# A change to a kernel

A Trainium2 kernel in raw Bass. Each change is traced through the code before it is run; then its result is given, and at the end why.

## The inputs

From the reference program:

~~~python
D_MODEL = 1024
BATCH = 1
SEQ = 1024
DEPTH = 1
HG_HEADS = 8
HG_KEY = 128
HG_VAL = D_MODEL // HG_HEADS
HG_FDIM = HG_HEADS * HG_KEY
HG_VDIM = HG_HEADS * HG_VAL
HG_CHUNK = 64
ATT_GROUPS = ((128, 1), (512, 4), (2048, 16))
N_GROUPS = 3
ATT_HEADS = 8
ATT_HEAD_DIM = 64
ATT_DIM = ATT_HEADS * ATT_HEAD_DIM
ROPE_THETA = 10000.0
N_BRANCH = 2
NORM_EPS = 1e-6
IN_SIZES = (HG_FDIM, HG_FDIM, HG_VDIM, HG_VDIM, 3 * N_GROUPS * ATT_DIM, ATT_DIM, N_BRANCH * D_MODEL)
IN_COLS = HG_FDIM * 2 + HG_VDIM * 2 + 3 * N_GROUPS * ATT_DIM + ATT_DIM + N_BRANCH * D_MODEL
IN_SPLITS = (HG_FDIM, 2 * HG_FDIM, 2 * HG_FDIM + HG_VDIM, 2 * HG_FDIM + 2 * HG_VDIM,
             2 * HG_FDIM + 2 * HG_VDIM + 3 * N_GROUPS * ATT_DIM,
             2 * HG_FDIM + 2 * HG_VDIM + 3 * N_GROUPS * ATT_DIM + ATT_DIM)
kernel_name = "hybrid_hgrn2_dilated_attn_gated_merge"
_drawn_inputs = setup_inputs
def setup_inputs(seed: int = 0) -> dict:
    key = jax.random.key(seed)
    ks = jax.random.split(key, 12)
    x = jax.random.normal(ks[0], (BATCH, SEQ, D_MODEL), jnp.float32)
    offsets = jax.random.randint(ks[1], (BATCH, 1), 0, 4096, dtype=jnp.int32)
    positions = offsets + jnp.arange(SEQ, dtype=jnp.int32)[None, :]
    norm_w = 1.0 + 0.02 * jax.random.normal(ks[2], (DEPTH, D_MODEL), jnp.float32)
    w_in = jax.random.normal(ks[3], (DEPTH, D_MODEL, IN_COLS), jnp.float32) * D_MODEL ** -0.5
    lb_logits = 0.5 * jax.random.normal(ks[4], (DEPTH + 1, HG_FDIM), jnp.float32)
    hgrn_norm_w = 1.0 + 0.02 * jax.random.normal(ks[5], (DEPTH, HG_VAL), jnp.float32)
    w_branch_a = jax.random.normal(ks[6], (DEPTH, HG_VDIM, D_MODEL), jnp.float32) * HG_VDIM ** -0.5
    w_branch_b = jax.random.normal(ks[7], (DEPTH, ATT_DIM, D_MODEL), jnp.float32) * ATT_DIM ** -0.5
    w_out = jax.random.normal(ks[8], (DEPTH, D_MODEL, D_MODEL), jnp.float32) * D_MODEL ** -0.5
    final_norm_w = 1.0 + 0.02 * jax.random.normal(ks[9], (D_MODEL,), jnp.float32)
    return {"x": x, "positions": positions, "norm_w": norm_w, "w_in": w_in, "lb_logits": lb_logits,
            "hgrn_norm_w": hgrn_norm_w, "w_branch_a": w_branch_a, "w_branch_b": w_branch_b,
            "w_out": w_out, "final_norm_w": final_norm_w}
def setup_inputs(seed=0):
    import zlib
    import numpy as np
    out = dict(_drawn_inputs(seed))
    spreads = {}
    factors = {'norm_w': 5.93, 'lb_logits': 3.166, 'hgrn_norm_w': 23.616, 'final_norm_w': 8.113}
    for name, (base, spread) in spreads.items():
        noise = np.random.default_rng([zlib.crc32(name.encode()), seed]).standard_normal(out[name].shape)
        drawn = base * np.exp(spread * noise) if base else spread * noise
        out[name] = __import__('jax').numpy.asarray(drawn.astype(out[name].dtype))
    for name, factor in factors.items():
        out[name] = (out[name] * factor).astype(out[name].dtype)
    return out
~~~

## The kernel

This version passes the check below. Parts that the changes do not touch are left out, as marked.

~~~python
import numpy as np
from contextlib import ExitStack
import concourse.bass as bass
from concourse import mybir
P = 128
D_MODEL = 1024
SEQ = 1024
KT = D_MODEL // P
HEADS = 8
NB = SEQ // P
HALF = SEQ // 2
GROUPS = 3
DILATIONS = (1, 4, 16)
PAIRS = 4
EDIM = 64
HG_CHUNKS = 6
# ... lines 17 to 22 left out
NEG = -1e30
ROPE_THETA = 10000.0
TINY = 2.0 ** -64
def chunk_columns():
    hq, hf, hi, hg = (n * D_MODEL for n in range(4))
# ... lines 28 to 31 left out
    cols = []
# ... lines 33 to 40 left out
def shape_constants():
    s = np.arange(P)[:, None]
    level = np.zeros((2 + len(LEVELS[2:]), P, P), np.float32)
    c = np.arange(64)[None, :]
    level[0] = np.tile((s == 2 * c) | (s == 2 * c + 1), (1, 2))
    level[1] = np.tile(s == 2 * c, (1, 2))
    for j, span in enumerate(LEVELS[2:]):
        t = (c // span) * 2 * span + span + c % span
        level[j + 2] = np.tile((t // (2 * span) == s // (2 * span)) & (s % (2 * span) < span), (1, 2))
    i = np.arange(P)[None, :]
# ... lines 51 to 70 stand in the diff
    u8, i32 = mybir.dt.uint8, mybir.dt.int32
    ACT = mybir.ActivationFunctionType
    ALU = mybir.AluOpType
    ctx = ExitStack()
    with ctx:
        sem = lambda name: ctx.enter_context(nc.semaphore(name))
        top = [0]
        def place(name, shape, dt=f32):
            n = int(np.prod(shape[1:])) * {f32: 4, f32r: 4, i32: 4, bf16: 2, u8: 1}[dt]
            t = nc.alloc_sbuf_tensor_at(name, shape, dt, offset=top[0])
            top[0] += (n + 31) // 32 * 32
            assert top[0] <= nc.sbuf_usable_end // 32 * 32, (name, top[0])
            return t
        top[0] = (nc.sbuf_base + 31) // 32 * 32
        ident = place("ident", [P, P])
        col = place("col", [P, 4])
        norm_w = place("norm_w", [P, KT])
        w_stage = [place(f"w_stage{s}", [P, KT, P]) for s in range(2)]
        w_hi_at = top[0]
        w_hi = [place(f"w_hi{s}", [P, KT, P], f32r) for s in range(2)]
        w_lo = [place(f"w_lo{s}", [P, KT, P], f32r) for s in range(2)]
        top[0] = w_hi_at
# ... lines 93 to 110 stand in the diff
        level_mask = place("level_mask", [P, 6, HALF], u8)
        reset = place("reset", [P, SEQ])
# ... lines 113 to 118 left out
        lf = place("lf", [P, SEQ])
# ... lines 120 to 122 left out
        vv = place("vv", [P, NB, P])
        gg = place("gg", [P, SEQ])
# ... lines 125 to 138 left out
        sq_at = top[0]
        o_rs = place("o_rs", [P, SEQ])
        o_a = place("o_a", [P, SEQ])
        top[0] = sq_at
        sq_lo = place("sq_lo", [P, SEQ], f32r)
        sq_hi = place("sq_hi", [P, SEQ], f32r)
        gate = [place(f"gate{s}", [P, SEQ]) for s in range(2)]
# ... lines 146 to 179 stand in the diff
        ob_lo = place("ob_lo", [P, PAIRS, SEQ], f32r)
        mg_hi = place("mg_hi", [P, KT, SEQ], f32r)
# ... lines 182 to 189 stand in the diff
        br_in = [cos_t, sin_t, zz[0], zz[1]]
        top[0] = phase_base
        yy = place("yy", [P, NB, D_MODEL])
        fnw = part
        z_ps = [ctx.enter_context(nc.psum_tensor(f"z_ps{s}", [P, HALF], f32)) for s in range(2)]
        pa, pb, pc = (ctx.enter_context(nc.psum_tensor(n, [P, 2, HALF], f32)) for n in ("pa", "pb", "pc"))
# ... lines 196 to 201 stand in the diff
        x_loaded = [sem(f"x_loaded{t}") for t in range(NB)]
        ss_act, ss_dve, rms_done, rs_done, xn_done = (sem(n) for n in ("ss_act", "ss_dve", "rms_done", "rs_done", "xn_done"))
# ... lines 204 to 206 left out
        z_made = [sem(f"z_made{s}") for s in range(2)]
        z_taken = [sem(f"z_taken{s}") for s in range(2)]
        mask_done = sem("mask_done")
# ... lines 210 to 217 left out
        ors_done, on_done, oa_done = sem("ors_done"), sem("on_done"), sem("oa_done")
        sq_lo_done, oa_stored = sem("sq_lo_done"), sem("oa_stored")
# ... lines 220 to 227 stand in the diff
        st_made, pt_done, pu_made = sem("st_made"), sem("pt_done"), sem("pu_made")
        ob_taken = sem("ob_taken")
        den_ln, den_done, den_ag, ob_done, ob_stored = sem("den_ln"), sem("den_done"), sem("den_ag"), sem("ob_done"), sem("ob_stored")
# ... lines 231 to 242 left out
        first = lambda i: isinstance(i, int) and i == 0
        def value(eng, v):
            return v if isinstance(v, int) else eng.to_reg(v)
        UNITS = [(g, h, m) for g in range(GROUPS) for h in range(2) for m in range(4 if g < 2 else 2)]
        N_UNITS = len(UNITS)
        UNIT_SLOTS = {1: (0,), 2: (1, 2, 3), 3: (4, 5), 4: (6, 7), 5: (8, 9), 6: (10, 11), 7: (12, 13), 8: (14, 15),
                      9: (16, 17), 10: (18, 19)}
        SUM_AFTER = [1, 3, 5, 7, 9, 11, 13, 15, 16, 17, 18, 19]
# ... lines 251 to 258 stand in the diff
        N_MAX = 2 * GROUPS * NB
        max_count = lambda u: 2 * u if u <= 16 else 32 + 4 * (u - 16)
        def branch_tiles(n):
            return slice(0, HEADS) if n % 2 == 0 else slice(PAIRS * (n // 2 % 2), PAIRS * (n // 2 % 2 + 1))
        def out_stage(c):
            return out_stages[c if c < 6 else c - 6][:]
        max_bank = lambda g, m: pc if (g, m) == (2, 1) else pa
# ... lines 266 to 282 left out
        def _(sp):
# ... lines 284 to 290 left out
            for s, src in ((ident, "c_ident"), (norm_w, "norm_w")):
                sp.dma_start(s[:], d[src]).then_inc(const_in, 16)
# ... lines 293 to 298 left out
            sp.dma_start(pos_in[:].bitcast(i32), d["positions"].to_broadcast([P, SEQ])).then_inc(pos_loaded, 16)
# ... lines 300 to 308 stand in the diff
                        n = i * HG_CHUNKS + c
                        split = value(sp, n + 1)
                        sp.wait_ge(const_in, 32)
                        sp.wait_ge(w_lo_done, split)
                        sp.dma_start(w_stage[c % 2][:], d["w_in"][bass.ds(n + 2, 1)].rearrange("a p k c -> (a p) k c")).then_inc(w_loaded[c % 2], 16)
                    if prev and c == 1:
                        taken = value(sp, i * HG_CHUNKS)
# ... lines 316 to 323 left out
                    if cur and c == 5:
                        taken = value(sp, i * HG_CHUNKS + 5)
# ... lines 326 to 332 left out
            def load_stage(n, s):
                if isinstance(n, int) and n >= N_IN:
# ... lines 335 to 338 left out
                        src = d["w_out"][n - 16]
                    sp.dma_start(w_stage[s][:, 0:src.shape[1], :], src).then_inc(w_loaded[s], 16)
                else:
                    sp.dma_start(w_stage[s][:], d["w_in"][bass.ds(n, 1)].rearrange("a p k c -> (a p) k c")).then_inc(w_loaded[s], 16)
            def attention(i, prev, cur):
                for c in range(AT_CHUNKS):
                    n = N_HG + i * AT_CHUNKS + c
                    if cur:
                        split = value(sp, n + 1)
                        sp.wait_ge(const_in, 32)
                        sp.wait_ge(w_lo_done, split)
                        load_stage(n + 2, c % 2)
                    if first(i) and c == 1:
                        for s in range(2):
                            sp.wait_ge(z_taken[s], N_HG)
                        sp.dma_start(gate_d[1, HEADS - 1], gate[1][:]).then_inc(gate_stored[1], 16)
                        sp.wait_ge(lvl_made, N_UNIT_HG * HEADS)
# ... lines 356 to 361 stand in the diff
                            for s in range(2):
                                sp.wait_ge(gate_stored[s], 16 * HEADS)
# ... lines 364 to 386 stand in the diff
                        sp.wait_ge(ob_done, done)
                        sp.dma_start(o_b_d[bass.ds(i - 1, 1)].rearrange("a p t -> (a p) t"), o_b[:]).then_inc(ob_stored, 16)
            attention(0, False, True)
            with sp.Fori(1, PAIRS - 1) as i:
                attention(i, True, True)
            attention(PAIRS - 1, True, True)
            sp.wait_ge(rope_sum, 6 * PAIRS)
            for t in range(N_BR - 1):
                if t >= 4:
                    sp.wait_ge(br_lo_done, t - 3)
                src = o_a_d[t] if t < HEADS else o_b_d[t - HEADS]
                sp.dma_start(br_in[t % 4][:], src).then_inc(br_loaded[t % 4], 16)
            for j in range(KT):
                n = N_IN + 2 * j
# ... lines 401 to 430 left out
        @block.gpsimd
# ... lines 432 to 468 stand in the diff
                k, hf = u % KT, u // KT
# ... lines 470 to 508 left out
            def level_product(i, j):
# ... lines 510 to 518 left out
                if j == 0:
                    for c in range(NB):
                        q_side = qq[:, P * c:P * c + P].rearrange("p (n two) -> p n two", two=2)[:, :, 1]
# ... lines 522 to 586 left out
            def maxima(i, g, m, h):
                u = 2 * (g * 4 + m) + h
                if max_bank(g, m) is pc:
                    if not first(i):
                        pe.wait_ge(ob_taken, i * N_SUMS)
                elif u >= 2:
                    pe.wait_ge(mx_taken, i * N_MAX + max_count(u - 1))
# ... lines 594 to 608 stand in the diff
            def scores_t(i, u):
# ... lines 610 to 644 stand in the diff
                pe.wait_ge(pt_done, (i - 1) * N_UNITS + u + 1)
                made = (i - 1) * N_SUMS
                for blk, at, n in unit_keys(g, m):
                    for q in range(n):
                        bank = (blk + q) // 4
                        opens = (blk + q) % 4 == 0 and q == (1 if g == 0 and blk else 0)
                        closes = (blk + q) % 4 == 3 and q == 0
# ... lines 652 to 770 left out
        def _(act):
# ... lines 772 to 802 left out
            def take(n, hf, dst, func, **kw):
                act.wait_ge(z_made[hf], n + 1)
                nc.scalar.activation(dst[:, HALF * hf:HALF * (hf + 1)], z_ps[hf][:], func, **kw).then_inc(z_taken[hf], 1)
# ... lines 806 to 878 left out
            def attention(i, prev, cur):
                for slot in range(2 * AT_CHUNKS):
# ... lines 881 to 884 left out
                    if first(i):
# ... lines 886 to 888 left out
                        if slot == 5:
# ... lines 890 to 900 stand in the diff
                        if prev:
# ... lines 902 to 908 stand in the diff
                        act.wait_ge(avt_made, i * 3 + g + 1)
                        for b in range(2):
                            dst = vb[:, g, 4 * b:4 * b + 4, :].rearrange("p c (x e) -> p c x e", e=EDIM)[:, :, 0:3:2, :]
                            nc.scalar.activation(dst, pb[:, b, :].rearrange("p (c x e) -> p c x e", c=4, x=2), ACT.Copy).then_inc(av_taken, 1)
                    if cur:
# ... lines 914 to 934 stand in the diff
                        nc.scalar.activation(cos_t[:], cos_t[:], ACT.Sin).then_inc(sin_done, 1)
                        nc.scalar.activation(sin_t[:], sin_t[:], ACT.Sin).then_inc(sin_done, 1)
                    if prev and slot == (14 if cur else 13):
                        act.wait_ge(ob_taken, i * N_SUMS)
                        nc.scalar.activation(r_den[0:EDIM, :], acc[0][EDIM:P, :], ACT.Ln).then_inc(den_ln, 1)
                        nc.scalar.activation(r_den[EDIM:P, :], acc[1][0:EDIM, :], ACT.Ln).then_inc(den_ln, 1)
                        act.wait_ge(den_ln, 2 * i)
                        nc.scalar.activation(r_den[:], r_den[:], ACT.Exp, scale=-1.0).then_inc(den_done, 1)
                    if prev:
                        for u in UNIT_SLOTS.get(slot, ()):
                            act.wait_ge(st_made, (i - 1) * N_UNITS + u + 1)
                            cols = sum(P * k for _, _, k in unit_keys(UNITS[u][0], UNITS[u][2]))
                            if u >= 2:
                                act.wait_ge(pu_made, (i - 1) * N_UNITS + u - 1)
                            nc.scalar.activation(pt[u % 2][:, 0:cols], pb[:, u % 2, 0:cols], ACT.Exp).then_inc(pt_done, 1)
                    if not cur:
# ... lines 951 to 954 left out
                    if cur and slot == 17:
# ... lines 956 to 962 stand in the diff
                if t == HEADS:
                    act.wait_ge(st_made, (PAIRS - 1) * N_UNITS + 16)
                if t == N_BR - 1:
                    act.wait_ge(ob_done, 2 * PAIRS)
                    src = o_b
# ... lines 968 to 1017 left out
        def _(dve):
# ... lines 1019 to 1193 left out
            with dve.Fori(1, HEADS) as i:
                hgrn(i, True, True)
            def row_max(i, g, m, h):
                u = 2 * (g * 4 + m) + h
# ... lines 1198 to 1204 stand in the diff
                    dve.wait_ge(mask_done, MASKS)
                    if k == 0:
# ... lines 1207 to 1213 stand in the diff
            parts.append(float(np.float32(two_pi - parts[0] - parts[1])))
            magic = 1.5 * 2 ** 23
            lim = float(np.nextafter(np.float32(np.pi), np.float32(0)))
            steps = [0]
            def link(ins):
                steps[0] += 1
                ins.then_inc(rope_step, 1)
# ... lines 1221 to 1246 left out
            def attention(i, prev, cur):
                for slot in range(2 * AT_CHUNKS):
# ... lines 1249 to 1267 left out
                    if first(i):
# ... lines 1269 to 1273 left out
                        if slot == 12:
                            dve.wait_ge(oa_stored, 16 * HEADS)
                            for s in range(2):
                                dve.wait_ge(gate_stored[s], 16 * HEADS)
                    if prev and slot == 0:
                        dve.wait_ge(m_loaded, 16 * i)
                        r4 = m_rows[:, 1, :].rearrange("p (r i) -> p i r", r=4)
                        r16 = m_rows[:, 2, :].rearrange("p (r i) -> p i r", r=16)
# ... lines 1282 to 1321 stand in the diff
                            branch_lo(slot - 2)
                        if slot == 12:
                            branch_w_lo(N_IN + 1)
                        if slot == 13:
                            gated(0, 0)
# ... lines 1327 to 1332 stand in the diff
                            dve.wait_ge(ob_stored, 16 * i - 16)
                        for h in range(2):
                            rows = slice(EDIM * h, EDIM * (h + 1))
                            nc.vector.tensor_tensor(o_b[rows, :], acc[h][rows, :], r_den[rows, :], ALU.mult).then_inc(ob_done, 1)
            def branch_lo(t):
                dve.wait_ge(br_hi_done, t + 1)
                lo, hi = (oa_lo[:, t, :], oa_hi[:, t, :]) if t < HEADS else (ob_lo[:, t - HEADS, :], ob_hi[:, t - HEADS, :])
                src = o_b if t == N_BR - 1 else br_in[t % 4]
                nc.vector.tensor_tensor(lo, src[:], hi.bitcast(f32), ALU.subtract).then_inc(br_lo_done, 1)
            def branch_w_lo(n):
                kt, s = HEADS if n % 2 == 0 else PAIRS, n % 2
                dve.wait_ge(w_hi_done, n + 1)
                ks = branch_tiles(n)
# ... lines 1346 to 1365 left out
            def split_out_lo(n):
                c = n - N_IN - 16
                dve.wait_ge(w_hi_done, n + 1)
                hi, lo = (wq_hi, wq_lo) if c < 2 else (oa_hi, oa_lo)
                cols = slice(P * c, P * c + P)
# ... lines 1371 to 1434 left out
~~~

## The check

Each version is built for the chip and then run in the instruction-level simulator with its race detector on. The run must end, and the outputs must be finite and agree with the reference within bounds. A version can fail by a data race, a semaphore race, a deadlock, NaN or inf, wrong values, a read of memory that it has not written, or a refusal by the build. The simulator fills memory that was never written with NaN and refuses most reads of bytes that still belong to an earlier tile. The race detector takes semaphore waits and drains, with what follows from them, as order. Queue order serves between TensorE's matmuls and transposes, except in the row-tile case below; on another engine it does not order a compute instruction's write after an earlier compute instruction's read, whatever the distance. It also counts as data races, when nothing orders them, two engines on one PSUM bank and 32-partition quadrant, reads included; two matmuls from different row tiles of one tiling mode into one bank and quadrant; and two Pool instructions in which different Q7 cores both read or both write the same 16 partitions, the cores being counted from each operand's start partition. A wait on an engine's compute instruction covers its earlier compute instructions. Most reads of SBUF or PSUM bytes last written under another tensor's name are refused, padding included.

## Change 1, to the kernel above

~~~diff
--- before.py
+++ after.py
@@ -51,20 +51,17 @@
     own = np.where(i >= s, 0.0, NEG)
     after = np.where(s >= i, 0.0, NEG)
     same = np.where((i >= s) & (i // 64 == s // 64), 0.0, NEG)
-    mask_t = np.concatenate([own, after, own, same], 1).astype(np.float32)
-    mask_n = np.concatenate([after.T, own.T, same.T], 1).astype(np.float32)
+    mask = np.concatenate([own, after, own, same, same.T], 1).astype(np.float32)
     reset = np.ones((P, SEQ), np.float32)
     reset[:, ::P] = 0.0
     inv = (ROPE_THETA ** (-np.arange(0, EDIM, 2, dtype=np.float32) / np.float32(EDIM))).astype(np.float32)
     sign = np.where(np.arange(P) % EDIM < EDIM // 2, -1.0, 1.0)
     col = np.stack([np.tile(inv, 4), sign, np.full(P, EPS), np.full(P, 1.0 / P)], 1).astype(np.float32)
-    sel = np.zeros((2, 2, P), np.float32)
-    sel[0, 0] = sel[1, 1] = 1.0
     level[:, :, 64:] = level[:, ::-1, 64:]
     return {
         "c_level": np.ascontiguousarray(level.transpose(1, 0, 2)),
-        "c_mask_t": mask_t, "c_mask_n": mask_n, "c_reset": reset, "c_col": col,
-        "c_ident": np.eye(P, dtype=np.float32), "c_sel": sel,
+        "c_mask": mask, "c_reset": reset, "c_col": col,
+        "c_ident": np.eye(P, dtype=np.float32),
     }
 def build(nc, d, out):
     f32, f32r, bf16 = mybir.dt.float32, mybir.dt.float32r, mybir.dt.bfloat16
@@ -93,18 +90,8 @@
         out_stages = w_stage + [place(f"out_stage{s}", [P, KT, P]) for s in range(4)]
         cos_t = place("cos_t", [P, SEQ])
         sin_t = place("sin_t", [P, SEQ])
-        mask_n = place("mask_n", [P, 3 * P])
-        mask_b = place("mask_b", [P, 4 * P], bf16)
+        mask_b = place("mask_b", [P, 5 * P], bf16)
         ident_b = place("ident_b", [P, P], bf16)
-        sel = place("sel", [P, 2, P], f32r)
-        turns_at = top[0]
-        turns = place("turns", [P, SEQ])
-        top[0] = turns_at
-        shift = place("shift", [P, SEQ], f32r)
-        x_ss = place("x_ss", [P, NB])
-        warm = place("warm", [P, 1])
-        x_rms = place("x_rms", [P, NB])
-        x_rs = place("x_rs", [P, NB])
         h_hi = place("h_hi", [P, KT, SEQ], f32r)
         h_lo = place("h_lo", [P, KT, SEQ], f32r)
         phase_base = top[0]
@@ -146,34 +133,37 @@
         top[0] = late_base
         x_in = place("x_in", [P, NB, D_MODEL])
         x_sq = lf
-        level_in, mask_t_in, sel_in = gg, vv, vv
-        pos_in = sin_t
+        x_ss = place("x_ss", [P, NB])
+        warm = place("warm", [P, 1])
+        x_rms = place("x_rms", [P, NB])
+        x_rs = place("x_rs", [P, NB])
+        level_in, mask_in = gg, vv
+        pos_in, turns = sin_t, lf
         top[0] = phase_base
-        q_st = [[None, None], [None, None]]
-        for g, h in ((0, 0), (1, 0), (1, 1), (0, 1)):
-            q_st[g][h] = place(f"q_st{g}{h}", [P, SEQ], f32r)
-        k_dup = [[place(f"k_dup{g}{h}", [P, SEQ], f32r) for h in range(2)] for g in range(2)]
-        k_lo = [[place(f"k_lo{g}{h}", [P, SEQ], f32r) for h in range(2)] for g in range(2)]
-        q_full = place("q_full", [P, SEQ])
-        k_full = [place(f"k_full{h}", [P, SEQ]) for h in range(2)]
+        q_two, q_sh, k_two, k_sh = ([[None, None] for _ in range(GROUPS)] for _ in range(4))
+        sides = {"q_two": q_two, "q_sh": q_sh, "k_two": k_two, "k_sh": k_sh}
+        def place_side(name, g, h):
+            sides[name][g][h] = place(f"{name}{g}{h}", [P, SEQ], f32r if g < 2 else f32)
+        for name, g, h in (("q_two", 0, 0), ("q_two", 1, 0), ("q_two", 0, 1), ("q_sh", 0, 0), ("q_sh", 0, 1), ("q_two", 1, 1), ("q_sh", 1, 0),
+                           ("q_sh", 1, 1), ("k_two", 0, 0), ("k_two", 0, 1), ("k_sh", 0, 0), ("k_sh", 0, 1), ("k_two", 1, 0), ("k_two", 1, 1),
+                           ("k_sh", 1, 0)):
+            place_side(name, g, h)
         zz = [place(f"zz{s}", [P, SEQ]) for s in range(2)]
         z_swap = place("z_swap", [P, SEQ])
-        roped = place("roped", [P, SEQ])
         vb = place("vb", [P, GROUPS, NB, 3 * EDIM])
         m_all = place("m_all", [P, 2 * GROUPS * NB])
-        m_t = place("m_t", [2 * GROUPS * NB, P])
-        junk = place("junk", [P, 2, 2 * P])
         pt_at = top[0]
         pt = [place(f"pt{s}", [P, HALF]) for s in range(2)]
         acc = [place(f"acc{h}", [P, SEQ]) for h in range(2)]
-        s_ag = place("s_ag", [P, SEQ])
-        o_b = s_ag
-        v_t_at = top[0]
-        v_t = place("v_t", [P, SEQ])
+        for name, g, h in (("k_sh", 1, 1), ("q_sh", 2, 0), ("q_sh", 2, 1), ("k_sh", 2, 0), ("k_sh", 2, 1)):
+            place_side(name, g, h)
+        part_at = top[0] - 4 * SEQ
         top[0] = pt_at
         r_den = place("r_den", [P, SEQ])
         top[0] = pt_at
         m_rows = place("m_rows", [2, GROUPS, SEQ])
+        s_ag, o_b, v_t = z_swap, r_den, zz[0]
+        m_t = zz[1][0:2 * GROUPS * NB, 0:P]
         oa_hi, oa_lo = h_hi, h_lo
         top[0] = phase_base
         ob_hi = place("ob_hi", [P, PAIRS, SEQ], f32r)
@@ -182,8 +172,8 @@
         mg_lo = place("mg_lo", [P, KT, SEQ], f32r)
         wq_hi = place("wq_hi", [P, KT, 2 * P], f32r)
         wq_lo = place("wq_lo", [P, KT, 2 * P], f32r)
-        assert top[0] <= v_t_at
-        top[0] = v_t_at
+        assert top[0] <= part_at
+        top[0] = part_at
         part = place("part", [P, SEQ])
         o_stat = place("o_stat", [P, 3, NB])
         g_in = [cos_t, sin_t]
@@ -196,6 +186,7 @@
         gate_d = nc.dram_tensor("gate_d", [2, HEADS, P, SEQ], f32).ap()
         o_a_d = nc.dram_tensor("o_a_d", [HEADS, P, SEQ], f32).ap()
         o_b_d = nc.dram_tensor("o_b_d", [PAIRS, P, SEQ], f32).ap()
+        ag_d = nc.dram_tensor("ag_d", [PAIRS, P, SEQ], f32).ap()
         m_d = nc.dram_tensor("m_d", [PAIRS, 2 * GROUPS * NB, P], f32).ap()
         col_in = sem("col_in")
         const_in, lb_loaded, hg_loaded, pos_loaded, mask_loaded = (sem(n) for n in ("const_in", "lb_loaded", "hg_loaded", "pos_loaded", "mask_loaded"))
@@ -220,8 +211,9 @@
         gate_stored = [sem(f"gate_stored{s}") for s in range(2)]
         rope_step, sin_done = sem("rope_step"), sem("sin_done")
         swapped, rope_a, rope_b, rope_sum = sem("swapped"), sem("rope_a"), sem("rope_b"), sem("rope_sum")
-        qk_hi_done, qk_lo_done, k_dupped = sem("qk_hi_done"), sem("qk_lo_done"), sem("k_dupped")
-        k_padded = sem("k_padded")
+        qk_hi_done, qk_lo_done, q_dupped = sem("qk_hi_done"), sem("qk_lo_done"), sem("q_dupped")
+        padded, row_cleared, rows_in = sem("padded"), sem("row_cleared"), sem("rows_in")
+        ag_stored, ag_loaded = sem("ag_stored"), sem("ag_loaded")
         avt_made, av_taken = sem("avt_made"), sem("av_taken")
         mx_made, mx_taken, mt_made, mt_taken = sem("mx_made"), sem("mx_taken"), sem("mt_made"), sem("mt_taken")
         m_stored, m_loaded, mj_done, shift_done = sem("m_stored"), sem("m_loaded"), sem("mj_done"), sem("shift_done")
@@ -251,8 +243,8 @@
         SUM_SLOTS = {3: (0,), 4: (1,), 5: (2,), 6: (3,), 7: (4,), 8: (5,), 9: (6,), 10: (7, 8), 11: (9, 10), 12: (11,)}
         N_SUMS = len(SUM_AFTER)
         ROPE_STEPS = 16
-        MASKS = 11
-        PADS = 7
+        MASKS = 9
+        PADS = 19
         N_BR = HEADS + PAIRS
         N_UNIT_HG = 2 + len(LEVELS)
         MAX_SLOTS = {8 + u: ((u // 4, u % 4),) for u in range(8)} | {16: ((2, 0), (2, 1))}
@@ -300,9 +292,7 @@
             for s, src in ((reset, "c_reset"), (hgw, "hgrn_norm_w")):
                 sp.dma_start(s[:], d[src]).then_inc(hg_loaded, 16)
             sp.dma_start(level_in[:, 0:6 * P].rearrange("p (m c) -> p m c", c=P), d["c_level"]).then_inc(mask_loaded, 16)
-            sp.dma_start(mask_t_in[:, 0:4, :].rearrange("p a b -> p (a b)"), d["c_mask_t"]).then_inc(mask_loaded, 16)
-            sp.dma_start(sel_in[0:2, 4:6, :], d["c_sel"]).then_inc(mask_loaded, 16)
-            sp.dma_start(mask_n[:], d["c_mask_n"]).then_inc(mask_loaded, 16)
+            sp.dma_start(mask_in[:, 0:5, :].rearrange("p a b -> p (a b)"), d["c_mask"]).then_inc(mask_loaded, 16)
             def hgrn(i, prev, cur):
                 for c in range(HG_CHUNKS):
                     if cur:
@@ -356,6 +346,20 @@
                     if first(i) and c == 4:
                         sp.wait_ge(oa_done, HEADS)
                         sp.dma_start(o_a_d[HEADS - 1], o_a[:]).then_inc(oa_stored, 16)
+                    if prev and c == 0:
+                        if cur:
+                            taken = value(sp, n)
+                            sp.wait_ge(const_in, 32)
+                            for s in range(2):
+                                sp.wait_ge(z_taken[s], taken)
+                            sp.dma_start(ag_d[bass.ds(i - 1, 1)].rearrange("a p t -> (a p) t"), s_ag[:]).then_inc(ag_stored, 16)
+                        shifted = value(sp, 3 * i)
+                        sp.wait_ge(const_in, 32)
+                        sp.wait_ge(shift_done, shifted)
+                        for g in range(GROUPS):
+                            for h in range(2):
+                                dst = q_sh[g][h][EDIM * (1 - h):EDIM * (1 - h) + 1, :]
+                                sp.dma_start(dst.bitcast(f32) if g < 2 else dst, m_rows[h:h + 1, g, :]).then_inc(rows_in, 16)
                     if cur and c == 9:
                         if first(i):
                             sp.wait_ge(oa_stored, 16 * HEADS)
@@ -364,23 +368,36 @@
                         maxed = value(sp, i + 1)
                         sp.wait_ge(const_in, 32)
                         sp.wait_ge(mt_taken, maxed)
-                        sp.dma_start(m_d[bass.ds(i, 1)].rearrange("a m q -> (a m) q"), m_t[:]).then_inc(m_stored, 16)
-                        stored, normed = value(sp, 16 * i + 16), value(sp, 2 * i)
+                        sp.dma_start(m_d[bass.ds(i, 1)].rearrange("a m q -> (a m) q"), m_t).then_inc(m_stored, 16)
+                        stored = value(sp, 16 * i + 16)
                         sp.wait_ge(const_in, 32)
                         sp.wait_ge(m_stored, stored)
                         if prev:
-                            sp.wait_ge(ob_done, normed)
+                            kept = value(sp, 16 * i)
+                            sp.wait_ge(const_in, 32)
+                            sp.wait_ge(ob_stored, kept)
                         sp.dma_start(m_rows[:], m_d[bass.ds(i, 1)].rearrange("a (h g b) q -> (a h) g (b q)", h=2, g=GROUPS)).then_inc(m_loaded, 16)
                     if cur and 1 <= c <= 6:
-                        taken, rotated = value(sp, n), value(sp, i * 6 + c - 1)
+                        taken, rotated = value(sp, n), value(sp, i * 4 + c - 1 if c < 6 else i * 6 + 5)
                         sp.wait_ge(const_in, 32)
                         for s in range(2):
                             sp.wait_ge(z_taken[s], taken)
-                        if c > 1 or not first(i):
+                        if c == 6:
                             sp.wait_ge(rope_sum, rotated)
+                        elif c > 1:
+                            sp.wait_ge(qk_lo_done, rotated)
+                        elif prev:
+                            kept = value(sp, 16 * i)
+                            sp.wait_ge(const_in, 32)
+                            sp.wait_ge(ag_stored, kept)
                         for q in range(4):
                             o = q ^ 1
                             sp.dma_start(z_swap[32 * q:32 * q + 32, :], zz[(c - 1) % 2][32 * o:32 * o + 32, :]).then_inc(swapped, 16)
+                    if prev and cur and c == 7:
+                        rotated = value(sp, i * 6 + 6)
+                        sp.wait_ge(const_in, 32)
+                        sp.wait_ge(rope_sum, rotated)
+                        sp.dma_start(s_ag[:], ag_d[bass.ds(i - 1, 1)].rearrange("a p t -> (a p) t")).then_inc(ag_loaded, 16)
                     if prev and cur and c == 8:
                         done = value(sp, 2 * i)
                         sp.wait_ge(const_in, 32)
@@ -432,37 +449,57 @@
         def _(pool):
             nc.gpsimd.memset(inv128[:].bitcast(f32), 1.0 / P).then_inc(init_done, 1)
             pool.wait_ge(const_in, 32)
-            pool.wait_ge(mask_loaded, 4 * 16)
+            pool.wait_ge(mask_loaded, 2 * 16)
             for m in range(6):
                 src = level_in[:, P * m:P * (m + 1)].rearrange("p (a c) -> p a c", a=1).to_broadcast([P, 4, P])
                 nc.gpsimd.tensor_copy(level_mask[:, m, :].rearrange("p (a c) -> p a c", c=P), src).then_inc(mask_done, 1)
             pool.wait_ge(xt_made, 2 * KT)
             nc.gpsimd.memset(scores[:], 0.0).then_inc(mask_done, 1)
-            nc.gpsimd.tensor_copy(mask_b[:], mask_t_in[:, 0:4, :].rearrange("p a b -> p (a b)")).then_inc(mask_done, 1)
-            nc.gpsimd.memset(sel[:].bitcast(f32), 0.0).then_inc(mask_done, 1)
-            pool.wait_ge(mask_done, 9)
-            nc.gpsimd.tensor_copy(sel[0:2, :, :], sel_in[0:2, 4:6, :]).then_inc(mask_done, 1)
+            nc.gpsimd.tensor_copy(mask_b[:], mask_in[:, 0:5, :].rearrange("p a b -> p (a b)")).then_inc(mask_done, 1)
             nc.gpsimd.tensor_copy(ident_b[:], ident[:]).then_inc(mask_done, 1)
             pool.wait_ge(pv_made, HEADS)
             pool.wait_ge(lvl_made, N_UNIT_HG * HEADS)
-            nc.gpsimd.memset(vb[:], 1.0).then_inc(k_dupped, 1)
+            pads = [0]
+            def pad(part, what):
+                pads[0] += 1
+                nc.gpsimd.memset(part, what).then_inc(padded, 1)
+                pool.wait_ge(padded, pads[0])
+            pad(vb[:], 1.0)
+            def dup_queries(i, g):
+                for h in range(2):
+                    split, copied = value(pool, i * 4 + 2 * g + 1), value(pool, i * 4 + 2 * g + h)
+                    pool.wait_ge(const_in, 32)
+                    pool.wait_ge(qk_hi_done, split)
+                    if not first(i) or g or h:
+                        pool.wait_ge(q_dupped, copied)
+                    own, other = slice(EDIM * h, EDIM * (h + 1)), slice(EDIM * (1 - h), EDIM * (2 - h))
+                    nc.gpsimd.tensor_copy(q_two[g][h][other, :], q_two[g][h][own, :].bitcast(f32)).then_inc(q_dupped, 1)
+            def pad_group(g):
+                for h in range(2):
+                    other, row = slice(EDIM * (1 - h), EDIM * (2 - h)), slice(EDIM * (1 - h), EDIM * (1 - h) + 1)
+                    as_f32 = lambda ap: ap.bitcast(f32) if g < 2 else ap
+                    pad(as_f32(q_sh[g][h][other, :]), 0.0)
+                    pad(as_f32(k_sh[g][h][other, :]), 0.0)
+                    pad(as_f32(k_sh[g][h][row, :]), 1.0)
             pool.wait_ge(oa_done, HEADS)
-            for t in (*k_lo[0], *k_lo[1]):
-                nc.gpsimd.memset(t[:].bitcast(f32), 0.0).then_inc(k_padded, 1)
-            for t in k_full:
-                nc.gpsimd.memset(t[:], 0.0).then_inc(k_padded, 1)
-            pool.wait_ge(rope_step, ROPE_STEPS)
-            nc.gpsimd.memset(shift[:].bitcast(f32), 0.0).then_inc(k_padded, 1)
-            pool.wait_ge(k_padded, PADS)
-            with pool.Fori(0, PAIRS) as i:
+            dup_queries(0, 0)
+            pad_group(0)
+            dup_queries(0, 1)
+            pool.wait_ge(oa_stored, 16 * HEADS)
+            for s in range(2):
+                pool.wait_ge(gate_stored[s], 16 * HEADS)
+            pad_group(1)
+            pad_group(2)
+            assert pads[0] == PADS
+            for i in range(1, PAIRS):
                 for g in range(2):
-                    for h in range(2):
-                        split, copied = value(pool, i * 4 + 2 * g + 2), value(pool, i * 4 + 2 * g + h + 1)
-                        pool.wait_ge(const_in, 32)
-                        pool.wait_ge(qk_hi_done, split)
-                        pool.wait_ge(k_dupped, copied)
-                        own, other = slice(EDIM * h, EDIM * (h + 1)), slice(EDIM * (1 - h), EDIM * (2 - h))
-                        nc.gpsimd.tensor_copy(k_dup[g][h][other, :], k_dup[g][h][own, :].bitcast(f32)).then_inc(k_dupped, 1)
+                    dup_queries(i, g)
+                seen, cleared = value(pool, i * N_UNITS), value(pool, i * 2 - 1)
+                pool.wait_ge(const_in, 32)
+                pool.wait_ge(st_made, seen)
+                nc.gpsimd.memset(q_sh[2][0][EDIM:EDIM + 1, :], 0.0).then_inc(row_cleared, 1)
+                pool.wait_ge(row_cleared, cleared)
+                nc.gpsimd.memset(q_sh[2][1][0:1, :], 0.0).then_inc(row_cleared, 1)
         @block.tensor
         def _(pe):
             def x_transpose(u):
@@ -594,15 +631,17 @@
                 elif not first(i):
                     pe.wait_ge(mx_taken, i * N_MAX)
                 if g == 2:
-                    pe.wait_ge(k_padded, PADS)
+                    pe.wait_ge(padded, PADS)
+                    if not first(i):
+                        pe.wait_ge(row_cleared, i * 2)
                     pe.wait_ge(rope_sum, i * 6 + 6)
                 else:
-                    pe.wait_ge(qk_lo_done, i * 4 + 2 * g + 1)
-                    pe.wait_ge(k_dupped, i * 4 + 2 * g + h + 2)
+                    pe.wait_ge(qk_lo_done, i * 4 + 2 * g + 2)
+                    pe.wait_ge(q_dupped, i * 4 + 2 * g + h + 1)
                 for blk, at, before in max_queries(g, m):
                     lo = blk - 1 if before else blk
                     at += 0 if before or g == 2 else P
-                    q_side, k_side = (q_st[g][h], k_dup[g][h]) if g < 2 else (q_full, k_full[h])
+                    q_side, k_side = (q_two[g][h], k_two[g][h]) if g < 2 else (q_sh[2][h], k_sh[2][h])
                     last = nc.tensor.matmul(max_bank(g, m)[:, h, at:at + P * (blk + 1 - lo)], q_side[:, P * blk:P * blk + P],
                                             k_side[:, P * lo:P * blk + P], start=True, stop=True)
                 last.then_inc(mx_made, 1)
@@ -610,35 +649,26 @@
                 g, h, m = UNITS[u]
                 base = (i - 1) * N_UNITS
                 if u == 0:
-                    pe.wait_ge(shift_done, i)
+                    pe.wait_ge(rows_in, i * 96)
                     pe.wait_ge(av_taken, i * 6)
                 if u >= 2:
                     pe.wait_ge(pt_done, base + u - 1)
                 pe.wait_ge(qk_lo_done, i * 4)
-                pe.wait_ge(k_dupped, i * 4 + 1)
-                pe.wait_ge(k_padded, PADS)
+                pe.wait_ge(q_dupped, i * 4)
+                pe.wait_ge(padded, PADS)
                 pe.wait_ge(rope_sum, i * 6)
                 units = unit_keys(g, m)
                 cols = sum(P * n for _, _, n in units)
                 bank = pb[:, u % 2, 0:cols]
                 twice = lambda ap, n: ap.rearrange("p (a c) -> p a c", a=1).to_broadcast([P, n, ap.shape[1]])
-                mask = twice(mask_b[:, 3 * P:], 4) if g == 2 else mask_b[:, 0:cols] if cols == 3 * P else twice(mask_b[:, 0:2 * P], 2)
+                mask = twice(mask_b[:, 3 * P:4 * P], 4) if g == 2 else mask_b[:, 0:cols] if cols == 3 * P else twice(mask_b[:, 0:2 * P], 2)
                 nc.tensor.matmul(bank, ident_b[:], mask, start=True, stop=False)
-                if g == 2:
-                    row = shift[:].rearrange("p (i r) -> p r i", r=16)[:, 8 * m:8 * m + 8, :]
-                    nc.tensor.matmul(bank, sel[:, h, :], row, start=False, stop=False)
                 for blk, at, n in units:
                     dst = pb[:, u % 2, at:at + P * n]
                     ks, qs = slice(P * blk, P * blk + P), slice(P * blk, P * (blk + n))
-                    if g == 2:
-                        last = nc.tensor.matmul(dst, k_full[h][:, ks], q_full[:, qs], start=False, stop=blk == units[-1][0])
-                        continue
-                    nc.tensor.matmul(dst, k_dup[g][h][:, ks], q_st[g][h][:, qs], start=False, stop=False)
-                    nc.tensor.matmul(dst, k_lo[g][h][:, ks], q_st[g][h][:, qs], start=False, stop=False)
-                    row = shift[:, qs]
-                    if g == 1:
-                        row = shift[:].rearrange("p (n i r) -> p n r i", n=2, r=4)[:, blk % 2:blk % 2 + n, blk // 2, :]
-                    last = nc.tensor.matmul(dst, sel[:, h, :], row, start=False, stop=blk == units[-1][0])
+                    if g < 2:
+                        nc.tensor.matmul(dst, k_two[g][h][:, ks], q_two[g][h][:, qs], start=False, stop=False)
+                    last = nc.tensor.matmul(dst, k_sh[g][h][:, ks], q_sh[g][h][:, qs], start=False, stop=blk == units[-1][0])
                 last.then_inc(st_made, 1)
             def weighted(i, u):
                 g, h, m = UNITS[u]
@@ -890,11 +920,12 @@
                             act.wait_ge(lvl_taken, N_UNIT_HG * HEADS)
                         if slot == 7:
                             act.wait_ge(oa_done, HEADS)
-                        if slot == 12:
-                            act.wait_ge(k_dupped, 1)
+                        if slot == 11:
                             act.wait_ge(oa_stored, 16 * HEADS)
                             for s in range(2):
                                 act.wait_ge(gate_stored[s], 16 * HEADS)
+                        if slot == 12:
+                            act.wait_ge(padded, 1)
                     if cur and slot >= 5 and hf == 1 and slot <= 11:
                         j = (slot - 5) // 2
                         act.wait_ge(rope_sum, i * 6 + j + 1)
@@ -902,7 +933,9 @@
                             act.wait_ge(st_made, (i - 1) * N_UNITS + (8, 16)[j // 2])
                         for h in range(2):
                             rows = slice(EDIM * h, EDIM * (h + 1))
-                            last = nc.scalar.activation((q_st, k_dup)[j % 2][j // 2][h][rows, :], roped[rows, :], ACT.Copy)
+                            last = nc.scalar.activation((q_two, k_two)[j % 2][j // 2][h][rows, :], z_swap[rows, :], ACT.Copy)
+                            if j % 2:
+                                last = nc.scalar.activation(k_sh[j // 2][h][rows, :], z_swap[rows, :], ACT.Copy)
                         last.then_inc(qk_hi_done, 1)
                     if cur and slot in (15, 17, 19):
                         g = (slot - 15) // 2
@@ -914,21 +947,32 @@
                         if c < 6:
                             if not first(i) or c >= 2:
                                 act.wait_ge(rope_sum, i * 6 + c - 1)
-                            take(n, hf, zz[c % 2], ACT.Copy, scale=0.125 if c % 2 == 0 else 1.0)
+                            if prev and slot == 0:
+                                act.wait_ge(avt_made, i * 3)
+                            if prev and slot == 2:
+                                act.wait_ge(m_stored, 16 * i)
+                            r = DILATIONS[c // 2]
+                            w = HALF // r
+                            dst = zz[c % 2][:].rearrange("p (r i) -> p r i", r=r)[:, :, w * hf:w * (hf + 1)]
+                            act.wait_ge(z_made[hf], n + 1)
+                            nc.scalar.activation(dst, z_ps[hf][:].rearrange("p (i r) -> p r i", r=r), ACT.Copy,
+                                                 scale=0.125 if c % 2 == 0 else 1.0).then_inc(z_taken[hf], 1)
                         elif c < 9:
                             g = c - 6
                             act.wait_ge(z_made[hf], n + 1)
-                            if hf == 0 and (g or prev):
+                            if g == 0 and hf == 0:
+                                act.wait_ge(rope_sum, i * 6 + 5)
+                            elif hf == 0:
                                 act.wait_ge(avt_made, i * 3 + g)
-                            if g == 0 and hf == 0 and prev:
-                                act.wait_ge(shift_done, i)
                             r = DILATIONS[g]
                             w = HALF // r
                             dst = v_t[:].rearrange("p (r i) -> p r i", r=r)[:, :, w * hf:w * (hf + 1)]
                             nc.scalar.activation(dst, z_ps[hf][:].rearrange("p (i r) -> p r i", r=r), ACT.Copy).then_inc(z_taken[hf], 1)
                         else:
-                            if prev and hf == 0:
-                                act.wait_ge(ob_stored, 16 * i)
+                            if hf == 0:
+                                act.wait_ge(rope_sum, i * 6 + 6)
+                                if prev:
+                                    act.wait_ge(den_ag, i)
                             take(n, hf, s_ag, ACT.Silu)
                     if first(i) and slot == 3:
                         act.wait_ge(rope_step, ROPE_STEPS)
@@ -956,7 +1000,7 @@
                         act.wait_ge(mt_made, i + 1)
                         if prev:
                             act.wait_ge(m_stored, 16 * i)
-                        nc.scalar.activation(m_t[:], pc[0:2 * GROUPS * NB, 0, 0:P], ACT.Copy, scale=-1.0).then_inc(mt_taken, 1)
+                        nc.scalar.activation(m_t, pc[0:2 * GROUPS * NB, 0, 0:P], ACT.Copy, scale=-1.0).then_inc(mt_taken, 1)
             def branch_hi(t):
                 if t == 0:
                     act.wait_ge(z_made[1], N_IN)
@@ -1198,7 +1242,8 @@
                 todo = max_queries(g, m)
                 for k, (blk, at, before) in enumerate(todo):
                     lo, w = (at, 2 * P) if before else (at if g == 2 else at + P, P)
-                    mask = mask_n[:, 2 * P:] if g == 2 else mask_n[:, 2 * P - w:2 * P]
+                    mask = mask_b[:, 4 * P:] if g == 2 else mask_b[:, 2 * P - w:2 * P]
+                    peaks = max_bank(g, m)[:, h, lo:lo + w]
                     at_m = (h * GROUPS + g) * NB + blk
                     done = max_count(u) + k
                     made, written = value(dve, i * 20 + u + 1), value(dve, i * N_MAX + done - 1)
@@ -1207,7 +1252,7 @@
                         dve.wait_ge(mx_made, made)
                     if not first(i) or done >= 2:
                         dve.wait_ge(mx_taken, written)
-                    nc.vector.tensor_tensor_reduce(out=junk[:, done % 2, 0:w], in0=max_bank(g, m)[:, h, lo:lo + w], in1=mask, scale=1.0, scalar=NEG,
+                    nc.vector.tensor_tensor_reduce(out=peaks, in0=peaks, in1=mask, scale=1.0, scalar=NEG,
                                                        op0=ALU.add, op1=ALU.max, accum_out=m_all[:, at_m:at_m + 1]).then_inc(mx_taken, 1)
             two_pi = 2 * np.pi
             parts = [6.28125, float(np.float32(np.floor((two_pi - 6.28125) * 2 ** 20) / 2 ** 20))]
@@ -1282,40 +1327,38 @@
                         r1 = m_rows[:, 0, :]
                         nc.vector.tensor_tensor(r1.rearrange("p (i r) -> p i r", r=4), r1.rearrange("p (i r) -> p i r", r=4), r4, ALU.min).then_inc(mj_done, 1)
                         dve.wait_ge(mj_done, i)
-                        nc.vector.tensor_tensor(shift[0:2, :].rearrange("p (i r) -> p i r", r=16), r1.rearrange("p (i r) -> p i r", r=16), r16, ALU.min).then_inc(shift_done, 1)
+                        nc.vector.tensor_tensor(r1.bitcast(f32r).rearrange("p (i r) -> p i r", r=16), r1.rearrange("p (i r) -> p i r", r=16), r16, ALU.min).then_inc(shift_done, 1)
+                        dve.wait_ge(shift_done, 3 * i - 2)
+                        for g in (1, 2):
+                            nc.vector.tensor_copy(m_rows[:, g, :].rearrange("p (r i) -> p r i", r=DILATIONS[g]), r1.rearrange("p (i r) -> p r i", r=DILATIONS[g])).then_inc(shift_done, 1)
                     if cur and 4 <= slot <= 14 and hf == 0:
                         j = (slot - 4) // 2
                         dve.wait_ge(swapped, (i * 6 + j + 1) * 64)
-                        nc.vector.tensor_tensor(zz[j % 2][:], zz[j % 2][:], cos_t[:], ALU.mult).then_inc(rope_a, 1)
-                        nc.vector.tensor_tensor(z_swap[:], z_swap[:], sin_t[:], ALU.mult).then_inc(rope_b, 1)
+                        r = DILATIONS[j // 2]
+                        tokens = lambda t: t[:].rearrange("p (r i) -> p r i", r=r)
+                        angle = lambda t: t[:].rearrange("p (i r) -> p r i", r=r)
+                        nc.vector.tensor_tensor(tokens(zz[j % 2]), tokens(zz[j % 2]), angle(cos_t), ALU.mult).then_inc(rope_a, 1)
+                        nc.vector.tensor_tensor(tokens(z_swap), tokens(z_swap), angle(sin_t), ALU.mult).then_inc(rope_b, 1)
                         dve.wait_ge(rope_a, i * 6 + j + 1)
                         dve.wait_ge(rope_b, i * 6 + j + 1)
-                        r = DILATIONS[j // 2]
-                        nat = lambda t: t[:].rearrange("p (i r) -> p i r", r=r)
                         if j >= 4 and prev:
                             dve.wait_ge(st_made, i * N_UNITS)
-                        if j == 5:
-                            if first(i):
-                                dve.wait_ge(k_padded, PADS)
+                        if j >= 4:
                             for h in range(2):
                                 rows = slice(EDIM * h, EDIM * (h + 1))
-                                last = nc.vector.tensor_tensor(k_full[h][rows, :].rearrange("p (r i) -> p i r", r=r),
-                                                               zz[1][rows, :].rearrange("p (i r) -> p i r", r=r),
-                                                               z_swap[rows, :].rearrange("p (i r) -> p i r", r=r), ALU.add)
+                                dst = (q_sh, k_sh)[j % 2][2][h]
+                                last = nc.vector.tensor_tensor(dst[rows, :], zz[j % 2][rows, :], z_swap[rows, :], ALU.add)
                             last.then_inc(rope_sum, 1)
                         else:
-                            dst = roped if j < 4 else q_full
-                            nc.vector.tensor_tensor(dst[:].rearrange("p (r i) -> p i r", r=r), nat(zz[j % 2]), nat(z_swap), ALU.add).then_inc(rope_sum, 1)
+                            nc.vector.tensor_tensor(z_swap[:], zz[j % 2][:], z_swap[:], ALU.add).then_inc(rope_sum, 1)
                     if cur and 5 <= slot <= 11 and hf == 1:
                         j = (slot - 5) // 2
                         dve.wait_ge(qk_hi_done, i * 4 + j + 1)
-                        if first(i) and j == 1:
-                            dve.wait_ge(k_padded, PADS)
                         g = j // 2
                         for h in range(2):
                             own, other = slice(EDIM * h, EDIM * (h + 1)), slice(EDIM * (1 - h), EDIM * (2 - h))
-                            dst, hi = (q_st[g][h][other, :], q_st[g][h]) if j % 2 == 0 else (k_lo[g][h][own, :], k_dup[g][h])
-                            last = nc.vector.tensor_tensor(dst, roped[own, :], hi[own, :].bitcast(f32), ALU.subtract)
+                            dst, hi = (q_sh[g][h][own, :], q_two[g][h]) if j % 2 == 0 else (k_two[g][h][other, :], k_two[g][h])
+                            last = nc.vector.tensor_tensor(dst, z_swap[own, :], hi[own, :].bitcast(f32), ALU.subtract)
                         last.then_inc(qk_lo_done, 1)
                     if not cur:
                         if 2 <= slot <= N_BR:
@@ -1327,6 +1370,8 @@
                             branch_w_lo(N_IN + 2)
                     if prev and slot == (16 if cur else 14):
                         dve.wait_ge(den_done, i)
+                        if cur:
+                            dve.wait_ge(ag_loaded, 16 * i)
                         nc.vector.tensor_tensor(r_den[:], r_den[:], s_ag[:], ALU.mult).then_inc(den_ag, 1)
                         dve.wait_ge(den_ag, i)
                         if not isinstance(i, int) or i > 1:
~~~

### Trace

1. Hunks in order.
- Constants: `c_mask_t`, `c_mask_n` and `c_sel` become one `c_mask` of five [128,128] parts.
- Placement: `mask_n`, `sel`, `turns`, `shift` go; `mask_b` grows to 5P; `x_ss` to `x_rs` move to the late region; `turns` becomes `lf`.
- Attention layout: `q_two`, `q_sh`, `k_two`, `k_sh` for three groups; `s_ag = z_swap`, `o_b = r_den`, `v_t = zz[0]`, `m_t` inside `zz[1]`; `part` moves to `part_at`.
- `ag_d` is added, with semaphores `q_dupped`, `padded`, `row_cleared`, `rows_in`, `ag_stored`, `ag_loaded`. MASKS is 9, PADS 19.
- SP: one mask load; at `c == 0` an `s_ag` store and six row DMAs; new waits before the swap; an `s_ag` reload at c 7.
- Pool: pads, query copies and row clears.
- PE: `maxima` and `scores_t` take the new operands; the `sel` matmuls go.
- ACT: new copies, a permuting take, new waits.
- DVE: in-place reduction in PSUM, shift in `m_rows`, permuted rope, new low parts.

2. Mask counts. Pool emits 6 level copies, the `scores` memset, `mask_b` and `ident_b`: 9, equal to MASKS. `mask_loaded` gets two DMAs of 16 and Pool waits for 32. For `maxima`, `mask_b[:, 2 * P - w:2 * P]` with w = 256 reads `own, after` where the old array held `after.T, own.T`. With own NEG for i < s, own.T is NEG for s < i, which is exactly `after` (NEG where s < i). So `after.T` equals `own`, and the columns agree. Column 4P holds `same.T`. The values match.

3. Space. The attention region was about 12+1+2+2+1+1 buffers of 4 KiB plus `vb` 18 KiB, `junk` 2 KiB, `pt` and `acc` 12 KiB, `s_ag` and `v_t` 8 KiB: near 117 KiB. Now 15+2+1+5 buffers give 92 KiB, plus 18 and 12: near 122 KiB. The earlier part loses about 6.3 KiB, so the end does not rise. For `assert top[0] <= part_at`, 16+16+32+32+8+8 = 112 KiB stands against about 118. It holds.

4. Arithmetic of the new operands. `q_two` holds q_hi twice; `k_two` holds k_hi and k_lo; their product is q_hi·k. `q_sh` holds q_lo on own rows and one shift row on the other half; `k_sh` holds k_hi and a row of 1.0. Their product is q_lo·k_hi plus the shift. For group 2, `q_sh` carries the full query in f32. A stale shift row would spoil group 2 maxima, but Pool clears it after `st_made >= i * N_UNITS`, and `maxima` waits `row_cleared >= 2i`. Counts: after the first memset of trip i, 2i-1, the value waited for. That closes.

5. Pads: `vb` is 1, then three groups × two heads × 3 = 18, total 19 = PADS. Each pad waits for its count, so different cores never overlap in them. Query copies: at (i,g,h), the wait is 4i+2g+h and `maxima` waits one more; `scores_t` for pair i-1 waits 4i. Consistent. First pair: `pad_group(1)` waits for `oa_stored` and `gate_stored`, which SP issues in c 1 and c 4; `maxima` needs `padded` only at slot 16. No cycle there.

6. DVE in-place reduce: `out=peaks, in0=peaks` is fp32 in PSUM with one PSUM tensor input; `mask_b` is SBUF. The Trainium skill's PSUM page allows 4-byte VectorE writes and one PSUM tensor input. Legal.

7. Shift path. For i: the first min bumps `mj_done`; the second bumps `shift_done` to 3i-2; two copies bring it to 3i. SP waits `shifted = 3 * i`. For i = 1: 1, then 3. Six row DMAs then give `rows_in` 96 per trip. PE at u = 0 waits `pe.wait_ge(rows_in, i * 96)`. In the loop, i = 1 needs 96, i = 2 needs 192, both given at c 0 of that trip. `pt` overwrites `m_rows` only after `st_made`, hence after `rows_in`.

8. Which calls emit those DMAs? Pair i-1 is scored during `attention(i, prev)`. Four pairs need i = 1, 2, 3, 4. That i = 4 exists elsewhere is shown by `act.wait_ge(st_made, (PAIRS - 1) * N_UNITS + 16)`, a count of 76 out of 80, which only pair 3's scores with i = 4 can give, and by `act.wait_ge(ob_done, 2 * PAIRS)`. On SP the printed calls are `attention(0, False, True)`, `Fori(1, PAIRS - 1)` giving 1 and 2, and `attention(PAIRS - 1, True, True)` giving 3. Directly after stands `sp.wait_ge(rope_sum, 6 * PAIRS)` and the branch loads. The row block is guarded `if prev and c == 0` with an inner `if cur`, so it is written for a call with `cur` False, but no hunk adds one and none stands in these lines. SP's `rows_in` stops at 3 × 96 = 288, while PE at i = 4, u = 0 needs 384.

9. Could an unseen line (401 to 430) hold that call? In the earlier code each printed block of SP `attention` is gated on `cur` or `first(i)`, so such a call would have had no printed effect. Even so it would come too late. SP first runs the branch loop, where t = 4 needs `br_lo_done >= 1` and t = 10 needs 7. DVE's `branch_lo(slot - 2)` waits `br_hi_done`, made by ACT in its `not cur` slots. ACT slot 1 executes `act.wait_ge(st_made, (i - 1) * N_UNITS + u + 1)` = 61 before that slot's `if not cur` part. So at most a slot-0 `branch_hi` precedes it, unless several branch tiles are taken per slot, which lines 951 to 954 do not show. In any case t == HEADS waits for `st_made` 76, and SP's later work hangs on ACT too. `st_made` stays at 60, because PE waits on 384. SP waits on DVE, DVE on ACT, ACT on PE, PE on SP.

10. Before the change, `shift` was written by DVE alone, and PE waited `shift_done >= i`, so SP needed no part in the last pass. The new wait moved that duty to SP without a fourth trip.

11. Remaining places. `z_swap` as `s_ag`: the swap at c 1 waits `ag_stored >= 16i`, the reload at c 7 waits `rope_sum >= 6i+6`, and Silu at slot 18 waits `den_ag >= i`. In order. `m_rows` now waits `ob_stored >= 16i`, issued at c 8 of the same trip. Fine.

12. `v_t = zz[0]` is also `br_in[2]`. SP loads t = 2 after `rope_sum` 24, with `mt_taken` 4 and `ob_stored` 48 waited for before that at c 9. ACT's `v_t` writes precede `mt_taken` in its order, but PE's transposes of group 2 are ordered only if they stand before the `mt_made` transpose on PE. That PE line is left out, so a data race is possible and not shown.

13. Weighing. The missing fourth set of rows leaves `rows_in` at 288 against 384 on every schedule, so a run that reaches the last pass should stop there. The `zz[0]` overlap is a possible race slightly earlier, resting on an unseen order. The forecast is a deadlock.

Verdict before the run: it deadlocks (chance of passing: 4 in 100).

### Result

The version failed with a data race.

~~~text
RaceCondition: Single-core race (core 0)
WRITE(zz0_125) without proper synchronization with prior op READ(zz0_125) which is PE instruction #5719, but this WRITE is only synchronized with PE instructions through #5694. The current op is SDMA packets on HWDGE queue of SP (qSPDynamicHW) engines 0,1,2,3,4,5,6,7,8,9,10,11,12,13,14,15 (#264 on engine 0).
Prior Instruction I-4640 :  PE Matmult wait:S[av_taken]>=22 out=[dt.float32@pb_set:[[1024, 128], [1, 128]]] in=[dt.float32@ident_49_set:[[128, 128], [1, 128]], dt.float32@zz0_125_set:[[1024, 128], [1, 128]]] start_tensor_calc=True stop_tensor_calc=True is_transpose=True tile_size=(128, 128) tile_position=(0, 0) 
Current Instruction I-698 :  SP DMACopy out=[dt.float32@zz0_125_set:[[1024, 128], [1, 1024]]] in=[dt.float32@o_a_d_set+262144:[[1024, 128], [1, 1024]]] queue=qSPDynamicHW mode=Copy oob_is_err=True cce_op=AluOpType.bypass single_packet=False ant_dge_precooked=True  update:S[br_loaded2]+=16
~~~

## Trying a fix

Step 12: the DMA of `br_loaded2` is t = 2 into `zz0`; PE's read at `av_taken` 22 (3·6 + 4) is group 2 of the last `v_t`. SP needs `avt_made` 12. Step 8's missing fourth row pass, 288 against 384, needs the SP call too.

~~~diff
--- before.py
+++ after.py
@@ -408,4 +408,6 @@
                 attention(i, True, True)
             attention(PAIRS - 1, True, True)
+            attention(PAIRS, True, False)
+            sp.wait_ge(avt_made, GROUPS * PAIRS)
             sp.wait_ge(rope_sum, 6 * PAIRS)
             for t in range(N_BR - 1):
~~~

With `cur` False only the six row DMAs are emitted; they wait for `shift_done` 12, which DVE can reach from `m_loaded` 64 without any branch load, and bring `rows_in` to 384. The `avt_made` wait then puts the last transposes before the load into `zz[0]`. The last pass never ran before, so a hidden overlap with its new layout, such as `part` over `k_sh21`, is the main risk; the counts themselves close. Chance of passing: 77 in 100.

The patched version passed the check.

The run confirms the two added lines together; neither was tested alone, the stall of step 8 was never reached by a run, and the patched version was not run on a chip. The patch cures the race at its source and keeps the change's layout. It orders slightly more than is needed: the loads of t = 0 and 1 go into `cos_t` and `sin_t`, which need neither the `avt_made` wait nor the row DMAs before them. The PE lines that raise `avt_made` are left out, so its count of three a trip is read from ACT's waits.

## Why change 1 failed

`rope_sum` covers DVE's use of `zz[0]` as a rope buffer, not PE's later transposes of the values. Before the change `v_t` had its own place, so that wait was enough.

The deciding rule is the check's: a wait or a drain must order a DMA's write after a compute instruction's earlier read. The Trainium skill's page on DMA adds that DMA engines do not wait on semaphores: any wait is taken by the issuing sequencer before dispatch. On a chip (not run) the load could overwrite values PE still reads.

The trace in hindsight. Step 12 reached the place, then called the order of PE's group 2 transposes unseen, and step 13 ranked the deadlock first while noting that the race comes "slightly earlier".

The printed code shows more. In the failing version no printed line of SP waits on `avt_made`. ACT takes group 1 at slot 17, group 2 at slot 19, and writes `m_t` at slot 17. So SP's `mt_taken` is met without ACT ever having waited for the third transpose group. Only a PE order with group 2 before the maxima transpose would have covered the reads, and the slots speak against it. There t = 0 to 3 load with no wait beyond `rope_sum`, so that DMA needs nothing from the last pass, and a stall there cannot hold it back.

The deadlock of steps 8 and 9 recounts correctly on the printed lines. It did not show, as the race stopped the simulation; the patched version supplies the missing set with `attention(PAIRS, True, False)`. Step 10's "written by DVE alone" leaves out Pool's one memset of `shift`; only the rows of each pass came from DVE alone, and the conclusion stands.

To carry over. When a change moves a tensor into a buffer that a later phase overwrites, list every read and write of the new tenant, on every engine, and find for each the wait or explicit drain, direct or through other waits, that puts it before the overwrite (between TensorE's matmuls and transposes queue order serves, except in the row-tile case). Rank a missing order by where its second access is issued, ahead of a stall that comes later.
